# A change to a kernel

A Trainium2 kernel in raw Bass. Each change is traced through the code before it is run; then its result is given, and at the end why.

## The inputs

From the reference program:

~~~python
D_MODEL = 1024
BATCH = 1
SEQ = 512
DEPTH = 1
EPS = 1e-6
N_MOD = 6
CONV_WIDTH = D_MODEL
CONV_KERNEL = 31
MLSTM_HEADS = 4
MLSTM_HEAD_DIM = D_MODEL // MLSTM_HEADS
MLSTM_WIDTH = MLSTM_HEADS * MLSTM_HEAD_DIM
QK_CONV = 4
CHUNK = 64
D_FF = ((8 * D_MODEL + 3 * 256 - 1) // (3 * 256)) * 256
N_GLU = 2 * CONV_WIDTH
N_QK = 2 * MLSTM_WIDTH
N_V = MLSTM_WIDTH
N_O = MLSTM_WIDTH
N_IF = 2 * MLSTM_HEADS
N_MERGE = 2 * D_MODEL
N_IN = N_GLU + N_QK + N_V + N_O + N_IF + N_MERGE
IN_SPLITS = (N_GLU, N_GLU + N_QK, N_GLU + N_QK + N_V, N_GLU + N_QK + N_V + N_O,
             N_GLU + N_QK + N_V + N_O + N_IF)
F_BIAS_OFFSET = N_GLU + N_QK + N_V + N_O + MLSTM_HEADS
PLE_DIM = 256
D_MIX = D_MODEL
RET_HEADS = 4
RET_HEAD_DIM = 128
RET_WIDTH = RET_HEADS * RET_HEAD_DIM
RET_CHUNK = 128
MLA_HEADS = 8
MLA_NOPE_DIM = 64
MLA_ROPE_DIM = 32
MLA_QK_DIM = MLA_NOPE_DIM + MLA_ROPE_DIM
MLA_V_DIM = 64
MLA_WIDTH = MLA_HEADS * MLA_V_DIM
MLA_Q_LORA = 384
MLA_KV_LORA = 256
def setup_inputs(seed=0):
    out = dict(first_inputs(seed))
    for name, value in second_inputs(seed + 1).items():
        if name != "x":
            out[name + "_2"] = value
    return out
def setup_inputs(seed=0):
    import zlib
    import numpy as np
    out = dict(_drawn_inputs(seed))
    spreads = {}
    factors = {'conv_dw_b': 7.233,
     'conv_ln_b': 8.0,
     'b_conv_pw': 8.0,
     'qk_conv_b': 8.0,
     'mlstm_norm_g': 3.301,
     'mla_q_norm_2': 6.58,
     'mla_kv_norm_2': 4.16,
     'ple_norm_2': 3.585,
     'b_ple_gate_2': 8.0,
     'ret_gn_w_2': 8.0}
    for name, (base, spread) in spreads.items():
        noise = np.random.default_rng([zlib.crc32(name.encode()), seed]).standard_normal(out[name].shape)
        drawn = base * np.exp(spread * noise) if base else spread * noise
        out[name] = __import__('jax').numpy.asarray(drawn.astype(out[name].dtype))
    for name, factor in factors.items():
        out[name] = (out[name] * factor).astype(out[name].dtype)
    return out
~~~

## The kernel

This version passes the check below. Parts that the changes do not touch are left out, as marked.

~~~python
from contextlib import ExitStack
import numpy as np
import concourse.bass as bass
from concourse import mybir
ALU = mybir.AluOpType
ACT = mybir.ActivationFunctionType
AX = mybir.AxisListType
F32 = mybir.dt.float32
F32R = mybir.dt.float32r
I32 = mybir.dt.int32
D, S, T = 1024, 512, 4
NF = 2816
NFT = NF // 128
EPS = 1e-6
# ... lines 15 to 29 left out
TWO_PI_1 = 6.28125
TWO_PI_2 = float(np.float32(int((2 * np.pi - TWO_PI_1) * 2 ** 21) / 2 ** 21))
# ... lines 32 to 38 stand in the diff
ORDER = [(0, 0), (0, 1), (0, 2), (1, 0), (0, 3), (1, 1), (1, 2), (1, 3)]
TAPS = [[0, 0, 0, 1], [1, 1, 1, 1], [1, 1, 1, 1], [1, 1, 1, 1], [1.6, 1.6, 1.6, 1.6], [1.6, 1.6, 1.6, 1.6],
        [1.6, 1.6, 1.6, 1.6], [1.6, 1.6, 1.6, 1.6]]
LENT = 2
LNORM = (4, 1, 4, 4, 1, 2)
# ... lines 44 to 52 stand in the diff
class Ring:
    def __init__(self, first, n):
        self.free = [(first + i, ()) for i in range(n)]
# ... lines 56 to 67 left out
    def up(self, name, *labels, by=1):
        self.count[name] = self.count.get(name, 0) + by
        for label in labels:
            assert label not in self.now, label
            self.now[label] = (name, self.count[name])
        return self.sem(name), by
    def at(self, *label):
        if not self.known:
            return None
        name, value = self.known[label]
        return self.sem(name), value
class Waited:
    def __init__(self, e, signals):
        self.e, self.had = e, {}
    def wait_ge(self, *pairs):
        for pair in pairs:
            if pair is None:
                continue
            sem, value = pair
            if self.had.get(sem, 0) < value:
                self.had[sem] = value
                self.e.wait_ge(sem, value)
def plan():
    steps = []
    def add(name, *args):
        steps.append((name, args))
    main, misc, tmp = Ring(0, 4), Ring(4, 4), Ring(0, NT)
    small_at, kept = [0], [0]
    def scratch(n):
        if small_at[0] + n > 256:
            small_at[0] = 0
        small_at[0] += n
# ... lines 100 to 106 stand in the diff
    units = []
    W = {"cut": 4, "used": 0, "finished": 0, "owed": 0, "ahead": 4, "loaded": 0}
    lo_engine = ["dve"]
    def load():
        add("load", W["loaded"])
# ... lines 112 to 124 stand in the diff
            W["owed"] += 1
            return
        add("split", n, "dma" if n in BY_DMA else lo_engine[0])
        load()
    def factor_low(st, s):
        add("seven_low", st["which"], s)
        if s % 7 == 6:
            load()
    def factors(st, count):
        while st["made"] < min(count, st["total"]):
# ... lines 135 to 144 stand in the diff
                factor_low(st, s)
    def ready(eng=None, more=0):
        was = lo_engine[0]
        lo_engine[0] = eng or was
        while W["cut"] < W["finished"] + W["ahead"] + more:
# ... lines 150 to 160 left out
    def step(n=1):
# ... lines 162 to 201 left out
            add("lo", b, acts, n, 0, k0, k0 + kn, last, [("unit", n)] + [("tile", g)] * last)
# ... lines 203 to 210 left out
    def small(src, unit, count, kt, acts, evac, first=0):
        st = {}
# ... lines 213 to 222 left out
            add("lo", b, acts, n, at_, 0, kt, True, [("tile", g)] + [("unit", n)] * (c == count - 1))
# ... lines 224 to 228 left out
    def gemms(jobs, acts, together=2, hook=None):
        group = []
        for src, tile_no, evac, then in jobs[:together]:
# ... lines 232 to 270 left out
        for src, tile_no, evac, then in jobs[len(group):]:
# ... lines 272 to 310 left out
        def add(self, src, after, scale=None, eng="dve", last=False):
            if last:
                self.j, free = tmp.take()
                add("square", self.name, self.n, self.j, free, src, after, scale)
            elif self.n == 0:
                add("square", self.name, 0, self.a, self.free, src, after, scale)
                self.t = ("sq", self.name, 0)
            else:
                j, free = tmp.take()
                add("square", self.name, self.n, j, free, src, after, scale)
                add("sum", self.name, self.n, self.a, j, self.t, eng)
                self.t = ("ss", self.name, self.n)
                tmp.give(j, self.t)
            self.n += 1
            return ("sq", self.name, self.n - 1)
# ... lines 326 to 344 left out
            return ("bank", b) if self.at is None else ("small", self.at)
# ... lines 346 to 351 stand in the diff
        add("spread", name, src, b, bfree, after)
# ... lines 353 to 375 left out
    def normed(name, n, b, after, then=None):
        js = [None] * n
        def first(i):
# ... lines 379 to 722 left out
    def begin_seven(which):
        f0, f1 = SEVEN[which]
        st = {"which": which, "first": W["used"] + 2 * f0 + sum(st["slots"] - st["units"] for st in stages), "units": 2 * (f1 - f0),
# ... lines 726 to 730 left out
    def sevens(st, names):
        which, total = st["which"], st["total"]
        f0, f1 = SEVEN[which]
        for f in range(f0, f1):
            for z in range(2):
                units.append((*names(f, z), 0, 1024))
# ... lines 737 to 742 stand in the diff
        def first_copy(i):
            up[i], free = tmp.take()
            add("seven_copy", which, i, banks[0][0], up[i], free)
        def mid(i):
            add("seven_mid", which, i, f0 + i, gate[i], up[i])
            tmp.give(up[i], ("seven_mid", which, i))
# ... lines 749 to 751 left out
        def drain(step, i):
# ... lines 753 to 758 left out
        for s in range(total):
            i, step = divmod(s, 7)
            factors(st, s + 6)
            W["cut"] = max(W["cut"], st["first"] + (st["made"] + 1) // 2)
            if s in (total - 3, total - 1):
# ... lines 764 to 769 stand in the diff
                gate_one(i)
            elif step == 6:
                add("seven_up", which, i, banks[2][0], gate[i], up[i])
            b, half = SEVEN_BANK[step]
# ... lines 774 to 776 left out
        for step in range(4):
            drain(step, i)
        for (b, _), label in zip(banks, ("seven_copy", "seven_gate", "seven_up", "seven_last")):
            main.give(b, (label, which, i))
    def ffn_up(which, acts, names, hook=None):
        jobs = []
        st = begin_seven(which) if which in SEVEN else None
        def part(i):
# ... lines 785 to 789 left out
            def evac(b, g):
                add("up", which, i, b, g, pend["j"])
                tmp.give(pend["j"], ("hi", f"m{which}", i), ("lo", f"m{which}", i))
                return [("up", which, i)]
# ... lines 794 to 809 stand in the diff
                add("seven_t_high", which, 0)
            elif n == 3:
                add("seven_t_low", which, 0)
                add("seven_t_sum", which, 3)
                add("seven_t_high", which, 1)
            elif n == 4:
# ... lines 816 to 818 left out
            elif n == 5:
                add("seven_t_low", which, 3)
                add("seven_t_high", which, 2)
                add("seven_t_low", which, 2)
        gemms([(*job[:3], lambda n=n: halves(n)) for n, job in enumerate(jobs[:2 * f0])], acts, 1 + which, hook=hook)
# ... lines 824 to 830 stand in the diff
        n = take("w_pp", 0, 0, 512)
# ... lines 832 to 837 left out
            add("lo", b, "p0", n, i * 256, 0, 2, True, [("tile", g)] + [("unit", n)] * (i == 1))
# ... lines 839 to 1184 left out
    def e_squares():
        next(e_sums, None)
# ... lines 1187 to 1215 left out
def program(nc, A, out, known):
    steps, units = plan()
    ctx = ExitStack()
    with ctx:
        G = Signals(lambda name: ctx.enter_context(nc.semaphore(name)), known)
        up, at = G.up, G.at
# ... lines 1222 to 1224 left out
        def place(name, off, shape, dt=F32):
            return nc.alloc_sbuf_tensor_at(name, shape, dt, offset=base + off)
        P_ = [ctx.enter_context(nc.psum_tensor(f"bank{i}", [128, 512], F32)) for i in range(8)]
        o = 0
        XT = place("XT", o, [128, 8, S]); o += 16384
# ... lines 1230 to 1241 left out
        KEEP = place("kept", o, [128, 176]); o += 704
# ... lines 1243 to 1253 left out
        RROW = place("rrow", o, [128, S]); o += 2048
        TMP = [place(f"tmp{i}", o + 2048 * i, [128, S]) for i in range(NT)]; o += 2048 * NT
        o += -(base + o) % 512
        B = o
        CROW[0] = place("crow0", B + 13056, [128, 1024])
        MH = place("midh", B, [128, NFT, S], F32R)
        ML = place("midl", B + NFT * 2048, [128, NFT, S], F32R)
        PF = place("pf", B + 53248, [128, 8, S])
        TH = place("th", B + 28672, [128, 4, 4, 256], F32R)
        TL = place("tl", B + 73728, [128, 4, 4, 256], F32R)
        TS = place("ts", B + 73728, [128, 4, 4, 256])
        CP = place("convin", B, [128, 8, 542])
        GC = place("gconv", B, [128, 8, S])
        CO = place("convout", B + 17344, [128, 8, S])
# ... lines 1268 to 1275 left out
        IR, LF, BR, CR = [place(f"row{i}", B + 50176 + 2048 * i, [4, S]) for i in range(4)]
        ROWC = place("rowc", B + 66560, [4, 10, 128])
# ... lines 1278 to 1290 left out
        KR = place("kr", B + 59392, [128, S])
        RV = place("rv", B + 61440, [128, T, S])
        RQ = place("rq", B + 69632, [128, 2, S])
        RK = place("rk", B + 73728, [128, 2, S])
# ... lines 1295 to 1298 left out
        MIXO = place("mixo", B + 54272, [128, 8, S])
# ... lines 1300 to 1306 stand in the diff
        EE_0 = place("ee0", B + 77824, [128, 2, S])
        PIECES = ((PTS_0, PTH_0, PTL_0), (PTS, PTH, PTL))
        assert base + B + 90112 <= 229368, base + B + 90112
# ... lines 1310 to 1312 left out
        def vec(name, i, p=slice(0, 128)):
            return V_[p, VEC[name] + i:VEC[name] + i + 1]
        def const(name):
            return C_[:, CONST[name]:CONST[name] + 1]
        def sm(a, n):
            return SM[:, a:a + n]
# ... lines 1319 to 1329 left out
        def columns_of(src, n):
            kind, i = src
            if kind == "bank":
                return P_[i][:, 0:n]
            if kind == "keep":
                return keep(i, n)
            if kind == "var":
                return sm(i, 2 * n).rearrange("p (n two) -> p n two", two=2)[:, :, 1]
            return sm(i, n)
        seven_at = {which: (n0, count, total) for name, (which, n0, count, total) in
                    ((s, a) for s, a in steps if s == "seven_begin")}
        by_seven = [n0 + z for n0, count, _ in seven_at.values() for z in range(count)]
        cut = [n for n in range(len(units)) if n not in WHOLE and n not in by_seven]
# ... lines 1343 to 1367 left out
        def sum_of(which, s):
            z, q = factor_slot(which, s)
            return SUMS[z][:, q]
        def gate_unit(which, s):
            return seven_at[which][0] + 2 * (s // 7)
        def raw_half(n, z):
# ... lines 1374 to 1380 stand in the diff
            return (u - 6) % 6 if 8 <= u < 24 else u % 2
        def raw(n):
# ... lines 1383 to 1388 left out
        def fenced(name, *engines):
            return [at("fence", name, e) for e in engines or ("PE", "ACT", "DVE", "POOL")]
# ... lines 1391 to 1405 left out
        def _(e):
# ... lines 1407 to 1415 left out
            def load(n):
                name, tile, first, size = units[n]
# ... lines 1418 to 1494 left out
        def _(e):
# ... lines 1496 to 1507 left out
            def lo(b, acts, n, col, ka, kb, last, labels):
                low = HALVES[acts][1]
                for k in range(ka, kb):
                    q = slice(col + (k - ka) * 128, col + (k - ka + 1) * 128)
                    w.wait_ge(at("lo", acts, k))
# ... lines 1513 to 1515 left out
            def seven(which, s, b, half, free):
                i, step = divmod(s, 7)
# ... lines 1518 to 1528 stand in the diff
                        x = HH[:, k, 0:256] if step == 0 else HH[:, 4 + k, 0:256] if step == 1 else HH[:, 4 + k, 256:512]
# ... lines 1530 to 1532 left out
                    e.matmul(to, high_of(which, s)[:, q], x, start=k == 0, stop=False)
                    e.matmul(to, low_of(which, s)[:, q], x, start=False, stop=False)
                for k in range(4):
# ... lines 1536 to 1538 left out
                    else:
                        w.wait_ge(at("seven_t_low", which, t))
# ... lines 1541 to 1688 left out
        def _(e):
# ... lines 1690 to 1739 left out
            def qk(h, z, i, s, b, g, j, free, xp_free):
# ... lines 1741 to 1744 left out
                e.activation(TMP[j][:], XP[:, s, 0:512], ACT.Identity, bias=vec("qk_b", i),
                             scale=vec("qk_w", 4 * i)).then_inc(*up("s_qk_in", ("qk_conv", h, z, 0)))
# ... lines 1747 to 1749 left out
            def score(h, k, s, b, free, j, freej, jm, jd, cb):
                w.wait_ge(at("dm", h), at("m_rows", h), at("cb"), *each(freej))
                for t in range(k, T):
                    n = sum(T - i for i in range(k)) + t - k
                    src = TMP[jd if t == k else jm][:, token(t)]
                    e.activation(TMP[j][:, token(t - k)], src, ACT.Exp, bias=KEEP[:, cb + 4 * n + h:cb + 4 * n + h + 1],
                                 scale=-1.0).then_inc(*up("s_weight", *[("exp", h, k)] * (t == T - 1)))
# ... lines 1757 to 1761 left out
            def head_scale(h, cols, rr):
                st, ag, den, r, v2, ww, u = cols
                w.wait_ge(at("h_shift", h))
                for t in range(T):
                    e.activation(HT[:, t, 0:256], HT[:, t, 0:256], ACT.Identity, bias=sm(v2 + t, 1),
                                 scale=sm(u + t, 1)).then_inc(*up("s_head", *[("htn", h)] * (t == T - 1)))
# ... lines 1768 to 1792 left out
            def norm(name, i, j, free, b, after):
                w.wait_ge(at("norm", name, i))
                if name in ("n1", "n2"):
# ... lines 1796 to 1801 left out
                    w.wait_ge(*fenced("f1"), at("ada", 15))
                    e.activation(HH[:, i, :], PF[:, i, :], ACT.Identity, bias=shift).then_inc(
                        *up("s_cut_a", ("hi", name, i)))
                    if i % 2:
                        w.wait_ge(at("hi", name, i))
                        e.activation(PF[:, i, :], PF[:, i, :], ACT.Identity, bias=shift).then_inc(
                            *up("s_cut_a", ("full", i)))
                else:
# ... lines 1810 to 1815 stand in the diff
            def seven_t_high(which, t):
                w.wait_ge(at("seven_t_sum", which, t), *fenced(f"f{which}"))
                e.activation(TH[:, t, :, :], TS[:, t, :, :], ACT.Copy).then_inc(
                    *up("s_cut_a", ("seven_t_high", which, t)))
            def seven_high(which, s):
                w.wait_ge(at(*factor_free(which, s)))
                n = gate_unit(which, s)
                labels = {1: [("wh", n)], 6: [("wh", n + 1)]}.get(s % 7, [])
                if s % 7 in SEVEN_SUMS:
# ... lines 1825 to 1831 stand in the diff
            def seven_copy(which, i, b, j, free):
                w.wait_ge(at("seven", which, 7 * i), *each(free))
# ... lines 1834 to 1849 stand in the diff
                             scale=vec("g_mix", i)).then_inc(*up("s_ada_a", ("gmix", i)))
            def round_(i):
                w.wait_ge(at("full", "n1", i))
                e.activation(HH[:, i, :], FULL_1[:, i, :], ACT.Copy).then_inc(
                    *up("s_cut_a", ("hi", "n1", i)))
# ... lines 1855 to 1861 left out
            def up_(which, i, b, g, j):
                w.wait_ge(at("up_done", which, i))
                w.wait_ge(*fenced(f"f{which}"))
                e.activation(MH[:, i, :], TMP[j][:], ACT.Copy).then_inc(*up("s_cut_a", ("hi", f"m{which}", i)))
# ... lines 1866 to 1932 left out
            def emb_0(i, b, g):
                w.wait_ge(at("tile", g), *fenced("z"))
                e.activation(EE_0[:, i, :], P_[b][:], ACT.Copy).then_inc(*up("s_qkv", ("e0", i)))
            def emb(i, b, g):
                w.wait_ge(at("tile", g), *fenced("wo"))
                e.activation(EE[:, i, :], P_[b][:], ACT.Copy).then_inc(*up("s_qkv", ("e", i)))
            def pf_hi(i):
                w.wait_ge(at("x", 4, i), *fenced("e"))
                e.activation(HH[:, i, :], XT[:, i, :], ACT.Copy, scale=vec("g_pf", i)).then_inc(
                    *up("s_cut_a", ("hi", "n4", i)))
            def x2_hi(i):
                w.wait_ge(at("x", 5, i))
                e.activation(HH[:, i, :], XT[:, i, :], ACT.Copy).then_inc(*up("s_cut_a", ("hi", "x2", i)))
            def pg(i, b, g, j, free):
                w.wait_ge(at("tile", g), *each(free))
                e.activation(TMP[j][:], P_[b][:], ACT.Sigmoid, bias=vec("b_pg", i)).then_inc(
                    *up("s_gate", ("pg_gate", i)))
            run({"begin": begin, "split": split, "csil": csil, "square": square, "rsqrt": rsqrt, "root_table": root_table, "glu": glu, "gates": gates, "gates_low": gates_low, "rope_rows": rope_rows, "decay_cols": decay_cols, "qk": qk,
# ... lines 1951 to 1957 stand in the diff
                 "pf_hi": pf_hi, "x2_hi": x2_hi, "pg": pg, "fence": fence})
        @block.vector
        def _(e):
            w = Waited(e, G)
            up, fence = follow("DVE")
            def split(n, eng):
                if units[n][0] in ("w_if", "w_kr"):
# ... lines 1965 to 1967 left out
                    lo = units[n][0] == "w_if"
                    low = 1 if units[n][0] == "w_if" else 0
                    e.tensor_tensor(high[:, :, low, :], given[:, :, 1 - low, :],
                                    high[:, :, 1 - low, :].bitcast(F32), ALU.subtract).then_inc(
                        *up("s_w_low", ("wl", n)))
                elif eng == "dve":
                    w.wait_ge(at("wh", n))
                    e.tensor_tensor(spl(n), raw(n), sph(n).bitcast(F32), ALU.subtract).then_inc(
# ... lines 1976 to 1980 left out
            def turned_sums(name, a, b, bfree, after, at_):
                w.wait_ge(at("turned_sums", name))
                e.tensor_reduce(sm(at_, 4), P_[b][:].rearrange("p (t f) -> p t f", t=T), AX.X, ALU.add).then_inc(
                    *up("s_scale", ("cols", name)))
            def sum_pairs(i, a, j):
                w.wait_ge(at("ss", "x0", i), at("pairs", i - 2) if i > 3 else at("ss", "x0", 1))
# ... lines 1987 to 1996 stand in the diff
            def c_copy(z, b):
                w.wait_ge(at("c_rows", z))
                e.tensor_copy(CROW[0][:, z * 512:(z + 1) * 512], P_[b][:]).then_inc(*up("s_ada", ("c_copy", z)))
            def mod_dots(i, scale):
                p, z = i // 2, i % 2 + 2 * scale
# ... lines 2002 to 2010 left out
            def tap(i, j):
                src = CP[:, i, j:j + 512]
                wt = V_[:, VEC["dw_w"] + i * 31 + j:VEC["dw_w"] + i * 31 + j + 1]
                if j == 0:
                    w.wait_ge(at("conv_in", i), at("zpad", 0 if i < 6 else 2), at("mod", 7, 0))
                    ins = e.tensor_scalar(CO[:, i, :], src, wt, vec("dw_b", i), ALU.mult, ALU.add)
                else:
                    w.wait_ge(at("tap", i, j - 1))
                    ins = e.scalar_tensor_tensor(CO[:, i, :], src, wt, CO[:, i, :], ALU.mult, ALU.add)
                ins.then_inc(*up("s_conv", ("tap", i, j)))
            def conv_sum(i, j, first, z, free):
                a = TMP[j][:]
                w.wait_ge(at("tap", z, 30))
                if first is not None:
                    w.wait_ge(at("tap", 0, 30), *each(free))
                    ins = e.tensor_tensor(a, CO[:, 0, :], CO[:, 1, :], ALU.add)
                else:
                    w.wait_ge(at("conv_sum", z - 1))
                    ins = e.tensor_tensor(a, a, CO[:, z, :], ALU.add)
# ... lines 2030 to 2137 left out
                e.tensor_copy(AH[:, z, :], CO[:, z, :]).then_inc(*up("s_cut", ("hi", "a", z)))
# ... lines 2139 to 2180 left out
            def normlo(name, i, j):
# ... lines 2182 to 2185 left out
                if name == "n1":
                    w.wait_ge(at("whole", "n1", i))
                    ins = e.tensor_tensor(low[:, i, :], FULL_1[:, i, :], h[:, i, :].bitcast(F32), ALU.subtract)
                elif name == "n2":
                    shift = MOD[:, SHIFT[name] + i:SHIFT[name] + i + 1]
                    w.wait_ge(*fenced("f1"), at("ada", 15))
                    ins = e.scalar_tensor_tensor(low[:, i, :], PF[:, i, :], shift,
                                                 h[:, i, :].bitcast(F32), ALU.add, ALU.subtract)
                else:
# ... lines 2195 to 2212 stand in the diff
                e.tensor_tensor(TL[:, t, :, :], TS[:, t, :, :], TH[:, t, :, :].bitcast(F32),
                                ALU.subtract).then_inc(*up("s_cut", ("seven_t_low", which, t)))
            def seven_sum(which, s):
                w.wait_ge(at(*factor_free(which, s)))
# ... lines 2217 to 2237 stand in the diff
                    *up("s_w_low", ("seven_low", which, s), *labels))
            def seven_gate(which, i, b, b2, j, free, j2):
                w.wait_ge(at("seven", which, 7 * i + 3), at("seven_copy", which, i), *each(free))
                e.tensor_tensor(TMP[j][:].rearrange("p (z f) -> p z f", z=2),
# ... lines 2242 to 2247 stand in the diff
                                TMP[j][:, 256:512].unsqueeze(1).broadcast_to([128, 2, 256]),
                                P_[b][:].rearrange("p (z f) -> p z f", z=2), ALU.add).then_inc(
                    *up("s_ffn", ("seven_sums", which, i)))
                w.wait_ge(at("seven_sums", which, i))
                e.tensor_tensor(TMP[j][:, 256:512], TMP[j2][:, 0:256], P_[b][:, 256:512], ALU.add).then_inc(
                    *up("s_ffn", ("seven_up", which, i)))
            def seven_last(which, i, b, j2):
# ... lines 2255 to 2271 stand in the diff
                    e.tensor_tensor(TMP[j][:], P_[b][:], RROW[:], ALU.mult).then_inc(*up("s_ffn", ("up_gate", 2, i)))
            def up_(which, i, b, g, j):
                w.wait_ge(at("tile", g), at("up_gate", 1, i) if which == 1 else at("up_silu", i))
                if which == 1:
                    e.tensor_tensor(TMP[j][:], TMP[j][:], P_[b][:], ALU.mult).then_inc(
                        *up("s_ffn", ("up", 1, i), ("up_done", 1, i)))
                    w.wait_ge(at("hi", "m1", i), at("e0_spilt"))
# ... lines 2279 to 2288 stand in the diff
            def rot_turns(z, m, j, k):
                ang, kk = TRIG[:, 2 * z, :], TMP[j][:]
                by = (2048.0, 1.0)[m]
# ... lines 2292 to 2298 left out
                e.tensor_scalar(kk, ang, 1.0 / (by * 2 * np.pi), MAGIC, ALU.mult, ALU.add).then_inc(
                    *up("s_rot", ("rot_k", z, m, 0)))
                w.wait_ge(at("rot_k", z, m, 0))
                e.tensor_scalar(kk, kk, MAGIC, None, ALU.subtract).then_inc(*up("s_rot", ("rot_k", z, m, 1)))
            def rot_less(z, m, j):
                ang, kk = TRIG[:, 2 * z, :], TMP[j][:]
                by = (2048.0, 1.0)[m]
# ... lines 2306 to 2338 left out
                e.tensor_tensor(sm(v, 4), sm(r1, 4), sm(r1, 4), ALU.mult).then_inc(*up("s_scale", ("fin", 0)))
                w.wait_ge(at("fin", 0), at("cols", "x2g"))
                e.tensor_tensor(sm(v2, 4), sm(v, 4), sm(sums, 4), ALU.mult).then_inc(*up("s_scale", ("fin", 1)))
            def fin_rcol(r1, r2, rcol):
                w.wait_ge(at("rs", "fin"))
                e.tensor_tensor(keep(rcol, 4), sm(r1, 4), sm(r2, 4), ALU.mult).then_inc(*up("s_scale", ("rcol",)))
            def fin_rows(b):
                w.wait_ge(at("rows", "fin"))
                e.tensor_copy(RROW[:], P_[b][:]).then_inc(*up("s_scale", ("rrow", 1)))
                w.wait_ge(at("rrow", 1), at("sin", 0), at("cos", 0))
                e.tensor_tensor(SINR, SINR, RROW[:], ALU.mult).then_inc(*up("s_scale", ("sin_r",)))
                e.tensor_tensor(COSR, COSR, RROW[:], ALU.mult).then_inc(*up("s_scale", ("trig_r",)))
# ... lines 2351 to 2471 left out
                e.scalar_tensor_tensor(HL[:, i, :], XT[:, i, :], vec("g_pf", i), HH[:, i, :].bitcast(F32), ALU.mult,
                                       ALU.subtract).then_inc(*up("s_cut", ("lo", "n4", i)))
            def rrow2(b):
                w.wait_ge(at("rows", "x4"))
                e.tensor_copy(RROW[:], P_[b][:]).then_inc(*up("s_scale", ("rrow", 2)))
            def ecol(a, r):
                w.wait_ge(at("rs", "e"))
                e.tensor_copy(keep(a, 4), sm(r, 4)).then_inc(*up("s_scale", ("ecol",)))
            def x2_lo(i):
                w.wait_ge(at("hi", "x2", i))
                e.tensor_tensor(HL[:, i, :], XT[:, i, :], HH[:, i, :].bitcast(F32), ALU.subtract).then_inc(
# ... lines 2483 to 2487 left out
            def pg(i, b, g, j, free):
                w.wait_ge(at("pg_gate", i), at("es", i))
                e.tensor_tensor(TMP[j][:], TMP[j][:], EE[:, i, :], ALU.mult).then_inc(*up("s_x", ("pg_mul", i)))
                w.wait_ge(at("pg_mul", i), at("x", 5, i), at("lo", "x2", i))
                e.tensor_tensor(XT[:, i, :], XT[:, i, :], TMP[j][:], ALU.add).then_inc(*up("s_x", ("x", 6, i)))
            run({"split": split, "sum": total, "rsqrt": rsqrt,
                 "sum_pairs": sum_pairs, "turned_sums": turned_sums, "mod_dots": mod_dots, "c_copy": c_copy, "ada": ada, "glu_mul": glu_mul, "tap": tap, "conv_sum": conv_sum, "v": v, "gates_sum": gates_sum, "log_forget": log_forget, "decay": decay,
# ... lines 2495 to 2503 stand in the diff
                 "fin_x": fin_x, "latent": latent, "rope_rows": rope_rows, "q_turn": q_turn, "q_rope": q_rope, "kr_scale": kr_scale,
# ... lines 2505 to 2510 left out
        def _(e):
# ... lines 2512 to 2519 left out
            def split(n, eng):
                if eng == "pool":
                    w.wait_ge(at("wh", n))
                    e.tensor_tensor(spl(n), raw(n), sph(n).bitcast(F32), ALU.subtract).then_inc(
                        *up("s_w_low_p", ("wl", n)))
                if eng == "dma":
                    w.wait_ge(at("wn", n))
                    e.dma_start(spl(n), raw(n), accum_op=ALU.add).then_inc(*G.up(f"d_low{n % 4}", ("wl", n), by=16))
            def total(name, i, a, j, after, eng):
# ... lines 2529 to 2534 stand in the diff
                e.memset(VT[:, :, :, 256:257], 1.0).then_inc(*up("s_set", ("v_ones",)))
            def decay_begin(k1, free, mus):
# ... lines 2537 to 2539 left out
                e.memset(KEEP[0:4, mus:mus + 1], 0.0).then_inc(*up("s_set", ("mu0",)))
            def m_out():
                w.wait_ge(at("decay", 3))
                e.dma_start(A["m_scratch"], MROW[:]).then_inc(*G.up("d_mrow", ("m_out",), by=16))
# ... lines 2544 to 2547 left out
            def normlo(name, i, j):
# ... lines 2549 to 2552 left out
                e.tensor_tensor(low[:, i, :], PF[:, i, :] if name == "n2" else TMP[j][:], h[:, i, :].bitcast(F32), ALU.subtract).then_inc(
                    *up("s_cut_p", ("lo", name, i)))
            def up_(which, i, b, g, j):
                if which == 2:
                    w.wait_ge(at("hi", "m2", i))
                    e.tensor_tensor(ML[:, i, :], TMP[j][:], MH[:, i, :].bitcast(F32), ALU.subtract).then_inc(
                        *up("s_cut_p", ("lo", "m2", i)))
            def rope_full(name, h, b, g, j, free, k, free2):
                to = (RQ if name == "rq" else RK)[:, h % 2, :]
# ... lines 2562 to 2564 left out
                e.tensor_tensor(to, TMP[j][:], TMP[k][:], ALU.add).then_inc(*up("s_rope_p", (name, h)))
            def mix_ret():
                for h in (1, 3):
                    w.wait_ge(at("hi", "mix", h))
# ... lines 2569 to 2574 stand in the diff
def _tiles(w):
    k, n = w.shape
# ... lines 2577 to 2588 left out
def layout(x):
# ... lines 2590 to 2617 left out
    first, second = uq[:, :, 64:80].reshape(384, 128), uq[:, :, 80:96].reshape(384, 128)
# ... lines 2619 to 2678 left out
~~~

## The check

Each version is built for the chip and then run in the instruction-level simulator with its race detector on. The run must end, and the outputs must be finite and agree with the reference within bounds. A version can fail by a data race, a semaphore race, a deadlock, NaN or inf, wrong values, a read of memory that it has not written, or a refusal by the build. The simulator fills memory that was never written with NaN and refuses most reads of bytes that still belong to an earlier tile.

## Change 1, to the kernel above

~~~diff
--- before.py
+++ after.py
@@ -32,7 +32,7 @@
 TWO_PI_3 = float(np.float32(2 * np.pi - TWO_PI_1 - TWO_PI_2))
 MAGIC = 12582912.0
 PI_IN = 3.14159250259
-GMIX, GFFN = 0, 72
+GMIX, GFFN, FFEPS = 0, 72, 172
 BY_DMA = (*range(6, 24),)
 WHOLE = (0, 1, 2, 3,)
 ATTEND = (3, 2, 0, 7)
@@ -44,9 +44,9 @@
 BEFORE_LAST = {}
 TURNED_SUMS = ("ln", "x2", "x2g", "x4", "e")
 MIX_WORK = (2, 3)
-SEVEN = {1: (3, 14)}
-SEVEN_SUMS = (2, 3, 4, 5)
-SEVEN_BANK = ((0, 0), (1, 0), (2, 1), (1, 1), (3, 1), (2, 0), (3, 0))
+SEVEN = {1: (3, 14), 2: (3, 14)}
+SEVEN_SUMS = (2, 3, 4)
+SEVEN_BANK = ((0, 0), (1, 0), (1, 1), (2, 1), (3, 1), (2, 0), (3, 0))
 OPENING_WARM = ((512, 512, 400), (224,), (400,))
 SHIFT = {"n1": 0, "n2": 24}
 SCALE = 1.0 / float(np.sqrt(96.0))
@@ -100,7 +100,7 @@
         return small_at[0] - n
     def keepc(n):
         kept[0] += n
-        assert kept[0] <= 176
+        assert kept[0] <= FFEPS
         return kept[0] - n
     def fence(name):
         add("fence", name)
@@ -112,13 +112,13 @@
         W["loaded"] += 1
     stages = []
     def split():
-        n = W["cut"]
+        c = n = W["cut"]
         for st in stages:
-            if st["first"] <= n < st["first"] + st["slots"]:
-                factors(st, 2 * (n - st["first"]) + 2)
+            if st["first"] <= c < st["first"] + st["slots"]:
+                factors(st, 2 * (c - st["first"]) + 2)
                 W["cut"] += 1
                 return
-            if n >= st["first"] + st["slots"]:
+            if c >= st["first"] + st["slots"]:
                 n -= st["slots"] - st["units"]
         W["cut"] += 1
         if n in WHOLE:
@@ -135,10 +135,12 @@
             s = st["made"]
             if s % 7 in SEVEN_SUMS:
                 add("seven_sum", st["which"], s)
-                if s % 7 == 5:
+                if s % 7 == 4:
                     load()
             add("seven_high", st["which"], s)
-            if s:
+            if s % 7 == 4:
+                factor_low(st, s - 2)
+            if s and s % 7 != 3:
                 factor_low(st, s - 1)
             st["made"] += 1
             if st["made"] == st["total"]:
@@ -346,6 +348,8 @@
     def rsqrt(name, src, n, scale, after):
         v, q, r = scratch(n), scratch(n), scratch(n)
         add("rsqrt", name, src, v, q, r, n, scale, after)
+        if name == "x4":
+            add("ff_eps", v)
         return r
     def spread(name, src, after):
         b, bfree = misc.take()
@@ -737,6 +741,8 @@
                 W["used"] += 1
         banks = [main.take() for _ in range(4)]
         gate, up = {}, {}
+        add("seven_third", which, 0)
+        add("seven_third", which, 1)
         def gate_one(i):
             gate[i], free = tmp.take()
             add("seven_gate", which, i, banks[0][0], banks[1][0], gate[i], free, up[i])
@@ -764,6 +770,10 @@
                 split()
             if i and step < 4:
                 drain(step, i - 1)
+            if step == 5 and i + 2 < f1 - f0:
+                add("seven_third", which, i + 2)
+            if which == 2 and i < 3 and step in (1, 3, 5):
+                e_squares()
             if step == 1:
                 first_copy(i)
             elif step == 4:
@@ -794,16 +804,18 @@
             return [(*names(i, 0), keep, None), (*names(i, 1), evac, None)]
         for i in range(NFT):
             jobs += part(i)
-        if which == 2:
-            jobs = [(*job[:3], e_squares) if 4 <= n < 13 else job for n, job in enumerate(jobs)]
         if not st:
             gemms(jobs, acts, 1 + which, hook=hook)
             return
         f0, f1 = SEVEN[which]
         def halves(n):
-            if n == 1:
+            if which == 2 and n < 2:
+                for i in range(4 * n, 4 * n + 4):
+                    add("seven_full", which, i)
+            elif n == 1:
                 for i in range(0, 8, 2):
                     add("seven_full", which, i)
+            if n == 1:
                 add("seven_t_sum", which, 0)
             elif n == 2:
                 add("seven_t_sum", which, 1)
@@ -824,7 +836,7 @@
         sevens(st, names)
         for n, (src, tile_no, evac, _) in enumerate(jobs[2 * f1:]):
             gemm(src, tile_no, 8, acts, evac)
-            if n % 2:
+            if n % 2 and which == 1:
                 ada_more(1 if ada_at[0] < 32 else 0)
     fence("f1")
     def embed_first():
@@ -1300,7 +1312,7 @@
         PTS = place("pts", B, [128, 2, S])
         PTH = place("pth", B + 4096, [128, 2, S], F32R)
         PTL = place("ptl", B + 8192, [128, 2, S], F32R)
-        EE = place("ee", B + 16384, [128, 8, S])
+        EE = place("ee", B + 12288, [128, 8, S])
         PTS_0 = place("pts0", B + 65536, [128, 2, S])
         PTH_0 = place("pth0", B + 69632, [128, 2, S], F32R)
         PTL_0 = place("ptl0", B + 73728, [128, 2, S], F32R)
@@ -1374,7 +1386,7 @@
             return RAW[n % NRAW][:, 512 * z:512 * z + 512]
         def undivided(which, s):
             n = gate_unit(which, s)
-            return raw_half(n, s % 7) if s % 7 < 2 else raw_half(n + 1, 1)
+            return raw_half(n, s % 7) if s % 7 < 2 else raw_half(n + 1, s % 7 - 5)
         def quarter(tiles, j, k):
             return tiles[:, 4 * j:4 * j + 4, 256 * k:256 * k + 256]
         def more(u):
@@ -1518,11 +1530,11 @@
                 to = P_[b][:, 256 * half:256 * half + 256]
                 if i == 0:
                     w.wait_ge(*each(free))
-                elif step in (0, 1, 2, 4):
-                    label = {0: "seven_copy", 1: "seven_gate", 2: "seven_up", 4: "seven_last"}[step]
+                elif step in (0, 1, 3, 4):
+                    label = {0: "seven_copy", 1: "seven_gate", 3: "seven_up", 4: "seven_last"}[step]
                     w.wait_ge(at(label, which, i - 1))
                 w.wait_ge(at("seven_low", which, s))
-                t = {2: 0, 3: 1, 5: 2, 6: 3}.get(step)
+                t = {3: 0, 2: 1, 5: 2, 6: 3}.get(step)
                 for k in range(4):
                     q = slice(128 * k, 128 * k + 128)
                     if t is None:
@@ -1810,6 +1822,11 @@
                     e.activation(HALVES[name][0][:, i, :], TMP[j][:], ACT.Copy).then_inc(
                         *up("s_cut_a", ("hi", name, i)))
             def seven_full(which, i):
+                if which == 2:
+                    w.wait_ge(at("x", 4, i), *fenced("f2"))
+                    e.activation(PF[:, i, :], XT[:, i, :], ACT.Copy, scale=vec("g_pf", i)).then_inc(
+                        *up("s_cut_a", ("full2", i)))
+                    return
                 w.wait_ge(at("lo", "n2", i))
                 e.activation(PF[:, i, :], PF[:, i, :], ACT.Identity,
                              bias=MOD[:, SHIFT["n2"] + i:SHIFT["n2"] + i + 1]).then_inc(*up("s_cut_a", ("full", i)))
@@ -1825,7 +1842,7 @@
                     w.wait_ge(at("seven_sum", which, s))
                     given = sum_of(which, s)
                 else:
-                    w.wait_ge(at("raw", n if s % 7 < 2 else n + 1))
+                    w.wait_ge(at("seven_third", which, s // 7) if s % 7 == 5 else at("raw", n if s % 7 < 2 else n + 1))
                     given = undivided(which, s)
                 e.activation(high_of(which, s), given, ACT.Copy).then_inc(
                     *up("s_w_high", ("seven_high", which, s), *labels))
@@ -1834,16 +1851,22 @@
                 e.activation(TMP[j][:, 0:256], P_[b][:, 0:256], ACT.Copy).then_inc(
                     *up("s_gate", ("seven_copy", which, i)))
             def seven_gate(which, i, b, b2, j, free, j2):
-                w.wait_ge(at("seven_gate", which, i))
+                w.wait_ge(at("seven_gate", which, i) if which == 1 else at("seven_scaled", i, 0))
                 e.activation(TMP[j][:, 0:256], TMP[j][:, 0:256], ACT.Silu).then_inc(
                     *up("s_gate", ("seven_silu", which, i, 0)))
             def seven_last(which, i, b, j2):
-                w.wait_ge(at("seven_last", which, i))
+                w.wait_ge(at("seven_last", which, i) if which == 1 else at("seven_scaled", i, 1))
                 e.activation(TMP[j2][:, 256:512], TMP[j2][:, 256:512], ACT.Silu).then_inc(
                     *up("s_gate", ("seven_silu", which, i, 1)))
             def seven_mid(which, i, f, j, j2):
                 w.wait_ge(at("seven_mid", which, i), *fenced(f"f{which}"))
+                if which == 2:
+                    w.wait_ge(at("e_spilt"))
                 e.activation(MH[:, f, :], TMP[j][:], ACT.Copy).then_inc(*up("s_cut_a", ("hi", f"m{which}", f)))
+            def seven_mid_low(which, i, f, j):
+                w.wait_ge(at("hi", f"m{which}", f))
+                e.activation(ML[:, f, :], MH[:, f, :].bitcast(F32), ACT.Copy, scale=-1.0).then_inc(
+                    *up("s_cut_a", ("less", f"m{which}", f)))
             def gmix(i):
                 w.wait_ge(at("mod", i, 1))
                 e.activation(KEEP[:, GMIX + i:GMIX + i + 1], MOD[:, 8 + i:9 + i], ACT.Identity, bias=vec("g_mix", i),
@@ -1951,7 +1974,7 @@
                  "qk_silu": qk_silu, "score": score, "vals": vals, "head_scale": head_scale, "turn": turn,
                  "gate_mul": gate_mul, "gc": gc, "gc_gate": gc_gate, "ln_mean": ln_mean, "ln_out": ln_out, "pw": pw, "norm": norm, "gmix": gmix, "round": round_,
                  "seven_full": seven_full, "seven_t_high": seven_t_high, "seven_high": seven_high, "seven_copy": seven_copy,
-                 "seven_gate": seven_gate, "seven_last": seven_last, "seven_mid": seven_mid,
+                 "seven_gate": seven_gate, "seven_last": seven_last, "seven_mid": seven_mid, "seven_mid_low": seven_mid_low,
                  "up_gate": up_gate, "up": up_, "rot_sin": rot_sin, "rot_cos2": rot_cos2, "down1": down1, "rv": rv,
                  "q_copy": q_copy, "k_copy": k_copy, "k_rope": k_rope, "vm": vm, "mla_score": mla_score,
                  "mla_turn": mla_turn, "rg": rg, "mix_ret": mix_ret, "mix_mla": mix_mla, "p_cut": p_cut, "e0": emb_0, "e": emb,
@@ -1987,10 +2010,19 @@
                 e.tensor_tensor(TMP[a][:], TMP[a][:], TMP[j][:], ALU.add).then_inc(*up("s_sum", ("pairs", i)))
             def rsqrt(name, src, v, q, r, n, scale, after):
                 w.wait_ge(*each(after))
-                e.tensor_scalar(sm(v, n), columns_of(src, n), scale, EPS, ALU.mult, ALU.add).then_inc(
-                    *up("s_scale", ("rs1", name)))
+                if name == "ff":
+                    w.wait_ge(at("ff_eps"))
+                    e.scalar_tensor_tensor(sm(v, n), columns_of(src, n), scale, KEEP[:, FFEPS:FFEPS + 4], ALU.mult,
+                                           ALU.add).then_inc(*up("s_scale", ("rs1", name)))
+                else:
+                    e.tensor_scalar(sm(v, n), columns_of(src, n), scale, EPS, ALU.mult, ALU.add).then_inc(
+                        *up("s_scale", ("rs1", name)))
                 w.wait_ge(at("rs2", name))
                 e.reciprocal(sm(r, n), sm(q, n)).then_inc(*up("s_scale", ("rs", name)))
+            def ff_eps(v):
+                w.wait_ge(at("rs1", "x4"))
+                e.tensor_scalar(KEEP[:, FFEPS:FFEPS + 4], sm(v, 4), EPS, None, ALU.mult).then_inc(
+                    *up("s_scale", ("ff_eps",)))
             def mod_dot(buf, n, et, label):
                 e.tensor_tensor_reduce(buf, buf, CROW[n][:], 1.0, vec("b_ada", et), ALU.mult, ALU.add,
                                        MOD[:, et:et + 1]).then_inc(*up("s_ada", label))
@@ -2195,18 +2227,21 @@
                     ins = e.tensor_tensor(low[:, i, :], TMP[j][:], h[:, i, :].bitcast(F32), ALU.subtract)
                 ins.then_inc(*up("s_cut", ("lo", name, i)))
             def seven_t_sum(which, t):
-                w.wait_ge(*[at("full", i) for i in range(8)], *[at("lo", "n2", i) for i in range(8)], at("e0_spilt"))
+                if which == 1:
+                    w.wait_ge(*[at("full", i) for i in range(8)], *[at("lo", "n2", i) for i in range(8)], at("e0_spilt"))
+                else:
+                    w.wait_ge(*[at("full2", i) for i in range(8)], *fenced("f2"))
                 to = TS[:, t, :, :]
                 if t == 0:
-                    ins = e.tensor_tensor(to, quarter(PF, 0, 1), quarter(PF, 0, 0), ALU.subtract)
+                    ins = e.tensor_tensor(to, quarter(PF, 0, 0), quarter(PF, 0, 1), ALU.subtract)
                 elif t == 1:
                     w.wait_ge(at("seven_t_sum", which, 0))
-                    ins = e.tensor_tensor(to, quarter(PF, 1, 1), TS[:, 0, :, :], ALU.subtract)
+                    ins = e.scalar_tensor_tensor(to, quarter(PF, 1, 1), -1.0, TS[:, 0, :, :], ALU.mult, ALU.subtract)
                 elif t == 2:
                     ins = e.tensor_tensor(to, quarter(PF, 1, 1), quarter(PF, 0, 1), ALU.subtract)
                 else:
                     w.wait_ge(at("seven_t_sum", which, 1))
-                    ins = e.tensor_tensor(to, quarter(PF, 1, 0), TS[:, 1, :, :], ALU.subtract)
+                    ins = e.scalar_tensor_tensor(to, quarter(PF, 1, 0), -1.0, TS[:, 1, :, :], ALU.mult, ALU.subtract)
                 ins.then_inc(*up("s_cut", ("seven_t_sum", which, t)))
             def seven_t_low(which, t):
                 w.wait_ge(at("seven_t_high", which, t))
@@ -2217,21 +2252,20 @@
                 n, to = gate_unit(which, s), sum_of(which, s)
                 labels = []
                 if s % 7 == 2:
-                    w.wait_ge(at("raw", n + 1))
+                    w.wait_ge(at("raw", n + 1), at("seven_third", which, s // 7))
                     ins = e.tensor_tensor(to, raw_half(n + 1, 0), raw_half(n + 1, 1), ALU.add)
                 elif s % 7 == 3:
                     w.wait_ge(at("raw", n), at("seven_sum", which, s - 1))
                     ins = e.tensor_tensor(to, sum_of(which, s - 1), raw_half(n, 0), ALU.subtract)
-                elif s % 7 == 4:
-                    w.wait_ge(at("raw", n), at("seven_sum", which, s - 1))
-                    ins = e.tensor_tensor(to, raw_half(n, 1), sum_of(which, s - 1), ALU.subtract)
                 else:
-                    w.wait_ge(at("raw", n), at("raw", n + 1))
-                    ins = e.tensor_tensor(to, raw_half(n, 0), raw_half(n + 1, 0), ALU.subtract)
+                    w.wait_ge(at("raw", n), at("seven_sum", which, s - 2))
+                    ins = e.tensor_tensor(to, raw_half(n, 1), sum_of(which, s - 2), ALU.add)
                     labels = [("wl", n)]
                 ins.then_inc(*up("s_w_low", ("seven_sum", which, s), *labels))
             def seven_low(which, s):
                 w.wait_ge(at("seven_high", which, s))
+                if s % 7 == 2:
+                    w.wait_ge(at("seven_sum", which, s + 2))
                 given = sum_of(which, s) if s % 7 in SEVEN_SUMS else undivided(which, s)
                 labels = [("wl", gate_unit(which, s) + 1)] if s % 7 == 6 else []
                 e.tensor_tensor(low_of(which, s), given, high_of(which, s).bitcast(F32), ALU.subtract).then_inc(
@@ -2242,6 +2276,10 @@
                                 TMP[j2][:, 0:256].unsqueeze(1).broadcast_to([128, 2, 256]),
                                 P_[b2][:].rearrange("p (z f) -> p z f", z=2), ALU.add).then_inc(
                     *up("s_ffn", ("seven_gate", which, i)))
+                if which == 2:
+                    w.wait_ge(at("seven_gate", 2, i), at("rrow", 2))
+                    e.tensor_tensor(TMP[j][:, 0:256], TMP[j][:, 0:256], RROW[:, 0:256], ALU.mult).then_inc(
+                        *up("s_ffn", ("seven_scaled", i, 0)))
             def seven_up(which, i, b, j, j2):
                 w.wait_ge(at("seven", which, 7 * i + 5), at("seven_gate", which, i))
                 e.tensor_tensor(TMP[j2][:].rearrange("p (z f) -> p z f", z=2),
@@ -2255,17 +2293,17 @@
                 w.wait_ge(at("seven", which, 7 * i + 6), at("seven_up", which, i))
                 e.tensor_tensor(TMP[j2][:], TMP[j2][:], P_[b][:], ALU.add).then_inc(
                     *up("s_ffn", ("seven_last", which, i)))
+                if which == 2:
+                    w.wait_ge(at("seven_last", 2, i))
+                    e.tensor_tensor(TMP[j2][:, 256:512], TMP[j2][:, 256:512], RROW[:, 256:512], ALU.mult).then_inc(
+                        *up("s_ffn", ("seven_scaled", i, 1)))
             def seven_mid(which, i, f, j, j2):
                 w.wait_ge(at("seven_silu", which, i, 0), at("seven_last", which, i))
-                e.tensor_tensor(TMP[j][:, 0:256], TMP[j][:, 0:256], TMP[j2][:, 0:256], ALU.mult).then_inc(
-                    *up("s_ffn"))
+                e.scalar_tensor_tensor(TMP[j][:, 0:256], TMP[j][:, 0:256], -1.0, TMP[j2][:, 0:256], ALU.mult,
+                                       ALU.mult).then_inc(*up("s_ffn"))
                 w.wait_ge(at("seven_silu", which, i, 1))
-                e.tensor_tensor(TMP[j][:, 256:512], TMP[j2][:, 256:512], TMP[j][:, 256:512], ALU.mult).then_inc(
-                    *up("s_ffn", ("seven_mid", which, i)))
-            def seven_mid_low(which, i, f, j):
-                w.wait_ge(at("hi", f"m{which}", f))
-                e.tensor_tensor(ML[:, f, :], TMP[j][:], MH[:, f, :].bitcast(F32), ALU.subtract).then_inc(
-                    *up("s_cut", ("lo", f"m{which}", f)))
+                e.scalar_tensor_tensor(TMP[j][:, 256:512], TMP[j2][:, 256:512], -1.0, TMP[j][:, 256:512], ALU.mult,
+                                       ALU.mult).then_inc(*up("s_ffn", ("seven_mid", which, i)))
             def up_gate(which, i, b, g, j, free):
                 if which == 2:
                     w.wait_ge(at("tile", g), at("rrow", 2), *each(free))
@@ -2279,10 +2317,8 @@
                     e.tensor_tensor(ML[:, i, :], TMP[j][:], MH[:, i, :].bitcast(F32), ALU.subtract).then_inc(
                         *up("s_cut", ("lo", "m1", i)))
                 else:
-                    e.tensor_tensor(TMP[j][:], TMP[j][:], P_[b][:], ALU.mult).then_inc(*up("s_ffn", ("up", 2, i)))
-                    w.wait_ge(at("up", 2, i))
-                    e.tensor_tensor(TMP[j][:], TMP[j][:], RROW[:], ALU.mult).then_inc(
-                        *up("s_ffn", ("up_done", 2, i)))
+                    e.tensor_tensor(TMP[j][:], TMP[j][:], P_[b][:], ALU.mult).then_inc(
+                        *up("s_ffn", ("up", 2, i), ("up_done", 2, i)))
             def rot_pos(j, k, free2):
                 w.wait_ge(at("pos"), *each(free2))
                 e.tensor_copy(TMP[k][:], TMP[j][:].bitcast(I32)).then_inc(*up("s_rot", ("rot_pos",)))
@@ -2495,9 +2531,8 @@
                  "decay_rows": decay_rows, "decay_cols": decay_cols, "qk": qk, "m_rows": m_rows, "weigh": weigh,
                  "head_norm": head_norm, "head_scale": head_scale, "gate_mul": gate_mul, "ln_sub": ln_sub,
                  "ln_cut": ln_cut, "ln_out": ln_out, "pw": pw, "pw_lo": pw_lo, "out": out_, "gains": gains, "norm": norm, "normlo": normlo,
-                 "seven_t_sum": seven_t_sum, "seven_t_low": seven_t_low, "seven_sum": seven_sum, "seven_low": seven_low,
+                 "ff_eps": ff_eps, "seven_t_sum": seven_t_sum, "seven_t_low": seven_t_low, "seven_sum": seven_sum, "seven_low": seven_low,
                  "seven_gate": seven_gate, "seven_up": seven_up, "seven_last": seven_last, "seven_mid": seven_mid,
-                 "seven_mid_low": seven_mid_low,
                  "up_gate": up_gate, "up": up_, "rot_pos": rot_pos, "rot_turns": rot_turns, "rot_less": rot_less,
                  "rot_sin": rot_sin, "rot_cos": rot_cos, "rot_cos2": rot_cos2, "down1": down1,
                  "down1_lo": down1_lo, "fin_cols": fin_cols, "fin_rcol": fin_rcol, "fin_rows": fin_rows,
@@ -2529,6 +2564,15 @@
                 if eng == "pool":
                     w.wait_ge(at("sq", name, i), at(*after))
                     e.tensor_tensor(TMP[a][:], TMP[a][:], TMP[j][:], ALU.add).then_inc(*up("s_sum_p", ("ss", name, i)))
+            def seven_third(which, i):
+                n = seven_at[which][0] + 2 * i
+                w.wait_ge(at("raw", n), at("raw", n + 1))
+                e.dma_start(raw_half(n + 1, 0), raw_half(n, 0), accum_op=ALU.add).then_inc(
+                    *G.up(f"d_third{i % 2}", ("seven_third", which, i), by=16))
+            def seven_mid_low(which, i, f, j):
+                w.wait_ge(at("less", f"m{which}", f))
+                e.dma_start(ML[:, f, :], TMP[j][:], accum_op=ALU.add).then_inc(
+                    *G.up(f"d_mid{f % 4}", ("lo", f"m{which}", f), by=16))
             def v_begin():
                 w.wait_ge(*fenced("v"))
                 e.memset(XP[:, :, 0:3], 0.0).then_inc(*up("s_set", ("zpad", 1)))
@@ -2569,6 +2613,7 @@
                     e.tensor_tensor(HL[:, h, :], RG[:, h, :], HH[:, h, :].bitcast(F32), ALU.subtract).then_inc(
                         *up("s_cut_p", ("lo", "mix", h)))
             run({"begin": begin, "zero_pads": zero_pads, "split": split, "sum": total, "v_begin": v_begin, "decay_begin": decay_begin, "m_out": m_out, "m_rows": m_rows,
+                 "seven_third": seven_third, "seven_mid_low": seven_mid_low,
                  "normlo": normlo, "up": up_, "rope_full": rope_full, "mix_ret": mix_ret,
                  "fence": fence})
         return G.now
~~~

### Trace

1. The diff, in order.
- Plan constants: FFEPS at columns 172 to 175 of KEEP; SEVEN gains `2: (3, 14)`; SEVEN_SUMS drops to 2, 3, 4; steps 2 and 3 swap banks.
- Plan order: `split` keeps the slot index in `c`; the `load()` moves from factor 5 to 4; the low of factor 2 is made at 4; `ff_eps` follows the x4 rsqrt; `seven_third` is added on Pool with semaphores d_third0/1; the nine `e_squares` calls move into `sevens`; `halves` changes for phase 2.
- Memory: EE goes from B+16384 to B+12288.
- PE: labels for steps 3 and 2 swap.
- ACT: `seven_full` for phase 2, `seven_third` wait for factor 5, `seven_scaled` waits, `seven_mid_low` writing -MH into ML.
- DVE: new eps column, sign changes in TS, sums and mids, RROW scaling of gate halves, one RROW product removed.
- Pool: accumulating DMAs `seven_third` and `seven_mid_low` (d_mid0 to 3).

2. Space. KEEP is 176 wide and `assert kept[0] <= FFEPS` reserves 172 to 175. PTL starts at B+8192 with 2*512*4 = 4096 bytes, so it ends at B+12288, exactly where EE starts. EE takes 16384 bytes and ends at B+28672, exactly where TH starts. No overlap.

3. MH and ML against their neighbours in phase 2. Seven tiles are f = 3 to 13. MH 13 ends at B+14*2048 = B+28672, below TH. ML 3 starts at B+45056+6144 = B+51200 and ML 13 ends at B+73728, where TL/TS start. ML 4 to 12 lie over PF (B+53248 to B+69632). PF is read by the four `seven_t_sum`; ACT waits for each of them in `seven_t_high` before it reaches `seven_mid_low`. Closed. EE begins at MH 6, that is i = 3; the nine `e_squares` calls are planned at s = 1, 3, 5, 8, 10, 12, 15, 17, 19, before i = 3 drains. ACT also waits `e_spilt`; its producer is left out.

4. Does the factor order read overwritten sums? Factor 2 forms (n+1,0)+(n+1,1) after `seven_third`; factor 3 subtracts (n,0) from sum 2; factor 4 adds (n,1) to sum 2. Low 2 is planned at 4, after sum 4, and waits `("seven_sum", which, s + 2)`. At 4 the order is sum 4, high 4, low 2, low 3. At 3 no low is made. If low shares the sum's bytes, the wait protects them. Raw n is released for DVE at sum 4, after lows 0 and 1, and sum 4 follows sum 2, which waited for the DMA that reads raw n. Closed.

5. `raw_half(n + 1, 0)` is rewritten by the accumulating DMA. Its readers are factor 2 (waits `seven_third`) and factor 5 (ACT now waits `seven_third`, DVE through `seven_high`). Factor 6 reads half 1 only. DMA with accumulate from GpSimd is the issuer the Trainium skill's DMA page requires. Legal.

6. Scaling. Phase 2 formerly multiplied the product by RROW; now only the gate half is scaled, so the output lacks a factor r. `ff_eps` stores EPS*v with v = mean + EPS = 1/r², which is the matching epsilon for `rsqrt("ff")`. Consistent. The write of -MH and the accumulate of TMP gives TMP-MH in ML, ordered by `less`.

7. d_third{i%2}: can third(i+2) be in flight with third(i)? For i ≥ 1 Pool has first passed `seven_mid_low(i-1)`, which hangs on ACT after high 7i+5, which waited for third(i). For i = 0 no drain precedes; the order then depends on raw slot reuse, and NRAW is left out. With four slots, raw n+4 follows sum 4, which follows third(0). Not decidable from the printed lines.

8. Can an engine reach a consumer of `seven_third` while Pool is held behind it? Inside `sevens`, third 0 and 1 are planned first, third(i+2) at step 5 of i. Factor 7(i+1)+2 is made at s = 7i+3 by `factors(st, s + 6)`; third(i+1) was planned at step 5 of i-1. Closed for middle trips; for i = 10 there is no later third.

9. The opening trip is different. Factors are also made by `split()`: `factors(st, 2 * (c - st["first"]) + 2)`, called from `ready` while `W["cut"] < W["finished"] + W["ahead"] + more`, with ahead starting at 4. Before `sevens`, `gemms(jobs[:6])` runs units 0 to 5 and `first` is their end. At unit 5, with units 0 to 4 finished, relative to unit 0, cut may reach 8, which is first+2. Slots first and first+1 are split: factors 0 to 3. With one more unit finished, factors 4 and 5 follow. So `seven_sum(2, 2)` and `(2, 3)` enter DVE's order before the evacuation `("up", 2, 2)` of unit 5.

10. What does that hold? `seven_sum(2, 2)` now waits `at("seven_third", which, 0)`. Its only producer is Pool, at the head of `sevens`, after every step of `gemms`. Pool's order before it contains `up_` for i = 2: `w.wait_ge(at("hi", "m2", i))`. That label comes from ACT `up_`, which waits `at("up_done", which, i)`. For phase 2 that comes from DVE `up_`, placed behind `seven_sum(2, 2)`. The circle is DVE sum → Pool third → Pool up(2,2) → ACT hi → DVE up → DVE sum. Queues run in program order, so no timing opens it.

11. Does phase 1 have the same circle? For which = 1 the low part is formed on DVE, and Pool `up_` does nothing unless `which == 2`. Pool can go on to third(1, 0), so DVE only pauses. The new phase 2 differs because Pool owns the lows of tiles 0 to 2. Left out: the bodies of `gemm`, `ready` and `begin_seven`, which fix how far `finished` lags. A lag of one further unit would keep sum 2 back.

12. Weighing. Memory moves, arithmetic and the release of raw slots close. The d_third order for i = 0 is only possible as a semaphore fault. The circle of step 10 would be certain on every schedule once the plan cuts two slots ahead of `first`. The forecast is a deadlock at the start of the second feed-forward; the doubt lies in the planner lines left out.

Verdict before the run: it deadlocks (chance of passing: 40 in 100).

### Result

The version deadlocked.

~~~text
DeadlockException: Deadlock detected!
simulate(): machine quiescent with 36 timeline(s) still parked — deadlock:
  core 0 I-11467: parked on SemWait { wait: SyncWait { sync_type: semaphore, id: 132, ant_name: Some("s_w_low"), wait_mode: sem_ge_imm, wait_value: Some(261), wait_reg: None }, receive_overhead_ns: 8 }
  core 0 I-14999: parked on SemWait { wait: SyncWait { sync_type: semaphore, id: 211, ant_name: Some("d_third0"), wait_mode: sem_ge_imm, wait_value: Some(112), wait_reg: None }, receive_overhead_ns: 7 }
  core 0 I-15993: parked on SemWait { wait: SyncWait { sync_type: semaphore, id: 148, ant_name: Some("s_cut_a"), wait_mode: sem_ge_imm, wait_value: Some(132), wait_reg: None }, receive_overhead_ns: 35 }
  core 0 I-7306: parked on SemWait { wait: SyncWait { sync_type: semaphore, id: 132, ant_name: Some("s_w_low"), wait_mode: sem_ge_imm, wait_value: Some(262), wait_reg: None }, receive_overhead_ns: 29 }
[cut]
~~~

## Trying a fix

Steps 9 and 10 found it. `d_third0` rises by 16 for `i` = 0, 2, 4, 6, 8, 10 of phase 1, which makes 96; 112 is therefore third(2, 0). The wait for `s_cut_a` 132 is likely Pool's on `("hi", "m2", i)`. The cut message does not place the `s_w_low` waits 261 and 262. A repair can plan the thirds that the opening factors need before those sums.

~~~diff
--- before.py
+++ after.py
@@ -135,4 +135,6 @@
             s = st["made"]
             if s % 7 in SEVEN_SUMS:
+                if s in (2, 9):
+                    add("seven_third", st["which"], s // 7)
                 add("seven_sum", st["which"], s)
                 if s % 7 == 4:
@@ -742,6 +744,4 @@
         banks = [main.take() for _ in range(4)]
         gate, up = {}, {}
-        add("seven_third", which, 0)
-        add("seven_third", which, 1)
         def gate_one(i):
             gate[i], free = tmp.take()
~~~

Pool now meets third(2, 0) and third(2, 1) directly before the sums that read them, so neither waits behind a later `up_`. The DMA waits for two raw units that the opening factors need as well, and its count stays 16 per trip. Later thirds keep their place at step 5. The remaining risks are the order on `d_third0` for trip 0, which rests on left-out raw slots, and a fault in phase 2 that the deadlock hid, in values or memory. Chance of passing: 80 in 100.

The patched version passed the check.

The run confirms the move of third 0 of phase 2; the trip-1 part was not tested alone, and the patched version was not run on a chip. The patch cures the fault, since Pool now meets each early DMA before the sum that reads it. The forecast's risk for trip 0 and the reading of the `s_cut_a` wait rest on left-out lines.

## Why change 1 failed

The rule comes from the code: each engine runs its steps in plan order, so a producer must not stand behind an instruction that needs its consumer or anything queued behind that consumer. Before the change no sum waited for Pool's `seven_third`, and `SEVEN` had no phase 2. Phase 1 escapes, since Pool's `up_` acts only for `which == 2`. A chip would hang too, as the circle is in the program; not run.

The trace in hindsight. The forecast was right, and step 10 decided it.

Step 3 is false in "ML 4 to 12 lie over PF": ML 12 starts at 45056 + 24576 = 69632, where PF ends, so 4 to 11. Step 8 is false in "made at s = 7i+3": `factors(st, s + 6)` reaches factor 7i+9 only when s + 6 = 7i+10, at s = 7i+4.

Steps 9 and 11 rested on the left-out bodies of `gemm` and `ready`; the result settles that sum 2 is cut early enough. Step 7's doubt over third 0 and third 2 lies in the left-out `NRAW`. The patched version still plans third 2 at step 5 of i = 0 and drew no report there.

To carry over. When a change adds a producer to another engine's queue or moves one there, compare its place in the plan with the earliest place where look-ahead puts its consumer. Do this in every phase where that queue waits on the consumer's engine, directly or through a third engine.
